# A change to a kernel

A Trainium2 kernel in raw Bass. Each change is traced through the code before it is run; then its result is given, and at the end why.

## The inputs

From the reference program:

~~~python
D_MODEL = 1024
BATCH = 1
SEQ = 256
DEPTH = 2
N_MIXERS = 2
Q_BLOCK = 128
ROPE_THETA = 10000.0
NORM_EPS = 1e-6
DIFF_HEAD_DIM = 64
DIFF_HEADS = D_MODEL // (2 * DIFF_HEAD_DIM)
DIFF_QK_WIDTH = DIFF_HEADS * 2 * DIFF_HEAD_DIM
DIFF_V_DIM = 2 * DIFF_HEAD_DIM
DIFF_V_WIDTH = DIFF_HEADS * DIFF_V_DIM
MLA_NOPE = 128
MLA_ROPE = 64
MLA_QK_DIM = MLA_NOPE + MLA_ROPE
MLA_V = 128
MLA_HEADS = D_MODEL // MLA_V
MLA_Q_LORA = 3 * D_MODEL // 8
MLA_KV_LORA = D_MODEL // 4
MLA_A_WIDTH = MLA_Q_LORA + MLA_KV_LORA + MLA_ROPE
N_GROUPS = 8
EXPERTS_PER_GROUP = 8
N_EXPERTS = N_GROUPS * EXPERTS_PER_GROUP
TOP_K = 2
EXPERT_FF = D_MODEL // 4
DEPTH_2 = 1
HEAD_DIM = 64
N_HEADS_SWA = D_MODEL // (2 * HEAD_DIM)
N_KV_SWA = max(1, N_HEADS_SWA // 4)
N_HEADS_FOX = D_MODEL // (2 * HEAD_DIM)
WINDOW = 128
BLOCK = 128
D_FF = ((8 * D_MODEL // 3 + 127) // 128) * 128
CONV_WIDTH = 3
EPS = 1e-6
NEG = -1e30
Q_A = N_HEADS_SWA * HEAD_DIM
KV_A = N_KV_SWA * HEAD_DIM
F_B = N_HEADS_FOX
def setup_inputs(seed=0):
    out = dict(first_inputs(seed))
    for name, value in second_inputs(seed + 1).items():
        if name != "x":
            out[name + "_2"] = value
    return out
def setup_inputs(seed=0):
    import zlib
    import numpy as np
    out = dict(_drawn_inputs(seed))
    spreads = {}
    factors = {'diff_lambda_k2': 4.106,
     'mla_q_a_norm': 5.603,
     'mla_kv_a_norm': 2.992,
     'mla_q_norm': 7.694,
     'mla_k_norm': 5.313,
     'moe_b_group': 3.882,
     'moe_b_expert': 3.93,
     'b_ada_2': 3.371,
     'g_attn_2': 7.717,
     'b_f_2': 3.42,
     'sinks_2': 170.309,
     'g_mlp_2': 4.803,
     'conv_b_2': 8.0}
    for name, (base, spread) in spreads.items():
        noise = np.random.default_rng([zlib.crc32(name.encode()), seed]).standard_normal(out[name].shape)
        drawn = base * np.exp(spread * noise) if base else spread * noise
        out[name] = __import__('jax').numpy.asarray(drawn.astype(out[name].dtype))
    for name, factor in factors.items():
        out[name] = (out[name] * factor).astype(out[name].dtype)
    return out
~~~

## The kernel

This version passes the check below. Parts that the changes do not touch are left out, as marked.

~~~python
import math
from contextlib import ExitStack
import numpy as np
import concourse.bass as bass
from concourse import mybir
ALU = mybir.AluOpType
ACT = mybir.ActivationFunctionType
F32 = mybir.dt.float32
I32 = mybir.dt.int32
AX = mybir.AxisListType.X
P = 128
S = 256
TT = S // P
D = 1024
DC = D // P
# ... lines 16 to 18 left out
NB = 512
RING = 12
UNIT = 2048
# ... lines 22 to 36 left out
HEADS = 8
ROT = 64
MLA_Q, MLA_KV, MLA_QK, NOPE = 384, 256, 192, 128
# ... lines 40 to 44 left out
class Kind:
    def __init__(self, experts, cap):
        self.experts, self.cap, self.step = experts, cap, experts * (cap + 1)
# ... lines 48 to 75 left out
    before = (np.arange(P)[:, None] < np.arange(P)[None, :]).astype(np.float32)
# ... lines 77 to 81 left out
def build(nc, t, out):
    with ExitStack() as ctx:
        def sb(name, shape, dt=F32):
            return ctx.enter_context(nc.sbuf_tensor(name, shape, dt))
        class Signal:
            def __init__(self, handle, base=0):
                self.sem, self.base = handle, base
# ... lines 89 to 93 left out
        def shared(kind, total):
            if kind not in counted_up:
                counted_up[kind] = [ctx.enter_context(nc.semaphore(kind)), 0]
            signal = Signal(*counted_up[kind])
            counted_up[kind][1] += total
            return signal
# ... lines 100 to 103 left out
        A = sb("A", [P, 8192])
# ... lines 105 to 113 left out
        ident, ones, before = at["ident"], at["ones"], at["before"]
# ... lines 115 to 139 left out
        modrow = sb("modrow", [P, NB])
# ... lines 141 to 143 left out
        bank = [ctx.enter_context(nc.psum_tensor(f"bank{i}", [P, NB], F32)) for i in range(8)]
# ... lines 145 to 147 left out
        unit_done = sem("unit_done")
        dve_step, pool_step = sem("dve_step"), sem("pool_step")
        class Steps:
            def __init__(self, signal):
                self.count_sem, self.n, self.eng = signal, 0, None
# ... lines 153 to 164 left out
        def plan(view, src):
            cursor[0] += 1
            return take((cursor[0] - 1) % RING, view, src)
        def plan_experts():
            base = len(units)
            from_ring = [(cursor[0] + k) % RING for k in range(RING)]
            first = [RING + 2, RING + 3, RING, RING + 1] + from_ring[0:11] + [RING + 4, RING + 5, RING + 6, from_ring[11]]
# ... lines 172 to 176 left out
        def slot(u):
            s = units[u][2]
            if s < RING:
                return ring[:, s, :]
            s -= RING
            return BC[:, s * UNIT:(s + 1) * UNIT] if s < IN_BC else A[:, (s - IN_BC) * UNIT:(s - IN_BC + 1) * UNIT]
        def load_unit(sp, u):
            view, src, s, nth, earlier = units[u]
            if earlier is not None:
                sp.wait_ge(*unit_done(earlier + 1))
            sp.dma_start(view(slot(u)), src).then_inc(unit_full[s].sem, 16)
# ... lines 188 to 191 left out
        def norm_stage(tile_ready, gain, shift=None, extra=(), late_root=False):
            st = Stage()
# ... lines 194 to 276 left out
        def keep_warm(pe, b, width, times=1):
            for _ in range(times):
                nc.tensor.matmul(bank[b][:, 0:width], ident, konst[:, P:P + width], start=True, stop=True)
        class OutStage:
            def __init__(self, blocks, add_to, heads_norm=None, gain=None):
                self.blocks, self.add_to, self.heads_norm, self.gain = blocks, add_to, heads_norm, gain
                self.summed, self.added = shared("block_summed", 2), shared("block_added", 2 * TT)
                self.turned = shared("turn_done", 4)
                self.out_v, self.out_a = shared("turn_out_v", TT), shared("turn_out_a", TT)
# ... lines 286 to 320 left out
            def product(self, pe, n):
                for u, view, cn, _ in self.blocks[n][1]:
# ... lines 323 to 328 left out
                    i.then_inc(unit_done.sem, 1)
            def add(self, dve, tt, n):
                if tt == 0:
                    dve.wait_ge(*self.summed(n + 1))
                else:
                    dve.wait_ge(*unit_done(self.blocks[n][1][-1][0] + 1))
                self.add_to(tt, n, bank[2 * (1 - tt) + n][:, :]).then_inc(self.added.sem, 1)
            def ready(self, eng, tt):
                eng.wait_ge(*self.added(2 * (tt + 1)))
            def tensor(self, pe, i, heads_ready):
                if self.heads_norm:
                    if i == HEADS - 1:
                        self.turn_heads(pe, 0, 0, heads_ready)
                    if i == HEADS + 2:
                        self.turn_heads(pe, 0, 1, heads_ready)
                    counts = (2, 2, 0, 2, 2, 2, 1, 1)
                else:
                    if i == HEADS:
                        self.turn_heads(pe, 0, 0, heads_ready)
                        self.turn_heads(pe, 0, 1, heads_ready)
                    counts = (0, 2, 2, 2, 2, 2, 2, 2)
                if i >= HEADS:
                    self.pieces(pe, sum(counts[:i - HEADS]), sum(counts[:i - HEADS + 1]))
                if i == 2 * HEADS - 1:
                    self.turn_heads(pe, 1, 0, heads_ready)
                    self.left = sum(counts)
# ... lines 355 to 357 left out
            def scalar(self, act, i):
                if i == (HEADS - 1 if self.heads_norm else HEADS):
                    self.evac_heads(act, 0, 0)
                if i == 2 * HEADS - 1:
                    self.evac_heads(act, 1, 0)
# ... lines 363 to 376 left out
        def project_stage(name, ready, lhs, blocks, evac, fold=None, sbanks=(0, 1, 2, 3), turn_next=None, parted=None):
            st = Stage()
            copied = shared("product_copied", TT * len(blocks))
# ... lines 380 to 383 left out
            def tensor(pe):
                for n, (w, parts) in enumerate(blocks):
                    if n >= 2:
                        pe.wait_ge(*copied(2 * (n - 1)))
                    total = sum(p[2] for p in parts)
                    for tiles in ([(0,), (1,)] if n == 0 else [(0, 1)]):
                        if n == 0:
                            ready(pe, tiles[0])
                        seen = 0
                        for u, view, cn, keep in parts:
                            split = parted if parted and n == 0 and tiles[0] == 0 and seen == 0 else None
                            if split:
                                pe.wait_ge(*split(16))
                            else:
                                unit_here(pe, u)
                            for tt in tiles:
                                for c in range(cn):
                                    if split and c == cn // 2:
                                        unit_here(pe, u)
                                    if turn_next and n == 0 and tt == 0 and seen + c == total - 2:
                                        turn_next(pe)
                                    i = nc.tensor.matmul(ps(n, tt)[:, 0:w], lhs(seen + c, tt), view(slot(u))[:, c, :],
                                                         start=(seen + c == 0), stop=(seen + c == total - 1))
                            seen += cn
                            if tiles[-1] == 1:
                                i.then_inc((unit_done if not keep else kept[0]).sem, 1)
# ... lines 410 to 416 left out
            def block_ready(eng, n):
                if n in kept_of:
                    eng.wait_ge(*kept[0](kept_of[n]))
                else:
                    eng.wait_ge(*unit_done(last_unit(n) + 1))
            def drain(eng):
                for n, (w, parts) in enumerate(blocks):
                    block_ready(eng, n)
                    for tt in range(TT):
                        evac(eng, n, tt, ps(n, tt)[:, 0:w]).then_inc(copied.sem, 1)
                    if fold:
                        fold(eng, n)
            st.tensor, st.drain, st.copied = tensor, drain, copied
            return st
        def square_units(w, ncols, order="(p c)", kc=DC, per=4, col0=0, nb=NB):
            src = w.rearrange("(p c) n -> p c n", c=kc) if order == "(p c)" else w.rearrange("(c p) n -> p c n", p=P)
            blocks = []
            for n0 in range(0, ncols, nb):
                wd = min(nb, ncols - n0)
                parts = []
                for c0 in range(0, kc, per):
                    cn = min(per, kc - c0)
                    def view(a, wd=wd, cn=cn):
                        return a[:, 0:cn * wd].rearrange("p (c n) -> p c n", c=cn)
                    u = plan(view, src[:, c0:c0 + cn, col0 + n0:col0 + n0 + wd])
                    parts.append((u, view, cn, False))
                blocks.append((wd, parts))
            return blocks
        def turn_stage(name, ready, jobs, scalar_only=False, fill_ready=None, banks=(4, 5),
                       beside=None):
            st = Stage()
            fills = [jobs[i:i + 2] for i in range(0, len(jobs), 2)]
            by_scalar = [scalar_only or f % 2 == 1 for f in range(len(fills))]
            turned, out_v, out_a = (shared("turn_done", len(fills)), shared("turn_out_v", by_scalar.count(False)),
                                    shared("turn_out_a", by_scalar.count(True)))
            def left(eng, f):
                (eng.wait_ge(*(out_a if by_scalar[f] else out_v)(by_scalar[0:f + 1].count(by_scalar[f]))))
            def tensor(pe):
                ready(pe)
                for f, fill in enumerate(fills):
                    if beside:
                        beside(pe, f)
                    if f >= len(banks):
                        left(pe, f - len(banks))
                    if fill_ready:
                        fill_ready(pe, f)
                    for k, (src, w, dst, scale) in enumerate(fill):
                        for tt in range(TT):
                            i = nc.tensor.transpose(bank[banks[f % len(banks)]][0:w, k * S + tt * P:k * S + (tt + 1) * P],
                                                    src(tt), ident)
                    i.then_inc(turned.sem, 1)
            def evac(eng, scalar):
                for f, fill in enumerate(fills):
# ... lines 470 to 472 left out
                    for k, (src, w, dst, scale) in enumerate(fill):
                        ps = bank[banks[f % len(banks)]][0:w, k * S:(k + 1) * S]
                        if scalar and scale is not None:
                            i = nc.scalar.activation(dst, ps, ACT.Identity, scale=scale)
                        elif scalar:
                            i = nc.scalar.activation(dst, ps, ACT.Copy)
                        elif scale is not None:
                            i = nc.vector.tensor_scalar(dst, ps, scale, None, ALU.mult)
                        else:
                            i = nc.vector.tensor_copy(dst, ps)
                    i.then_inc((out_a if scalar else out_v).sem, 1)
            def vector(dve):
                evac(dve, False)
            def scalar(act):
                evac(act, True)
# ... lines 488 to 494 stand in the diff
                            turned_in=pT, heads_ready=None, beside=None):
            st = Stage()
            items = TT * HEADS
            maps = len(heads[0][0])
            outs = 1 if mix else maps
            scored, masked, maxed = (shared("head_scored", maps * items), shared("head_masked", maps * items),
                                     shared("head_maxed", TT * sink))
            exped, mixed, turned = (shared("head_exped", items), shared("head_mixed", items if mix else 0),
                                    shared("head_turned", items))
            copied, summed, stored = (shared("head_copied", items), shared("head_summed", items),
                                      shared("head_stored", items))
# ... lines 506 to 513 left out
            def tensor(pe):
                ready(pe)
                def score(i):
# ... lines 517 to 519 left out
                    if beside:
                        beside.keys_ready(pe, i)
                    for m in range(maps):
                        pairs = heads[h][0][m]
# ... lines 524 to 527 left out
                def turn(i):
                    tt, h, w = place(i)
                    pe.wait_ge(*(mixed if mix else exped)(i + 1))
                    if i >= 1:
                        pe.wait_ge(*copied(i))
                    for m in range(outs):
                        for j in range(tt + 1):
                            x = nc.tensor.transpose(turn_bank[:, m * w + j * P:m * w + (j + 1) * P],
                                                    SC[:, i % 3, m, j * P:(j + 1) * P], ident)
                    x.then_inc(turned.sem, 1)
                def sum_v(i):
                    tt, h, w = place(i)
                    pe.wait_ge(*copied(i + 1))
                    if i >= 1:
                        pe.wait_ge(*stored(i))
                    dv_w = P // outs
                    for m in range(outs):
                        for j in range(tt + 1):
                            x = nc.tensor.matmul(out_bank[:, m * dv_w:(m + 1) * dv_w],
                                                 turned_p[:, i % 3, m * w + j * P:m * w + (j + 1) * P], heads[h][1](j, m),
# ... lines 548 to 550 left out
                    score(i)
                if filler:
                    filler.tensor(pe, 0)
                if beside:
                    beside.tensor(pe, 0)
                for i in range(items):
                    turn(i)
                    if i + ahead < items:
# ... lines 559 to 565 stand in the diff
                    out.tensor(pe, i, heads_out)
                    sum_v(i)
                out.tensor_end(pe, heads_out)
            def heads_out(eng, tt, g):
                if heads_ready:
                    heads_ready(eng, tt, g)
                else:
                    eng.wait_ge(*stored(HEADS * tt + 4 * g + 4))
            def vector(dve):
# ... lines 575 to 590 left out
                def weigh(i):
# ... lines 592 to 595 left out
                    if i >= 3:
                        dve.wait_ge(*stored(i - 2))
                    dv.done(nc.vector.reciprocal(rden[:, i % 3, 0:maps], den[:, i % 3, 0:maps]))
                    if mix:
# ... lines 600 to 605 left out
                def store(i):
# ... lines 607 to 615 left out
                    x.then_inc(stored.sem, 1)
# ... lines 617 to 631 left out
            def scalar(act):
                def exps(i):
                    tt, h, w = place(i)
                    if h < sink:
                        act.wait_ge(*maxed(sink * tt + h + 1))
                    for m in range(maps):
                        if h >= sink:
                            act.wait_ge(*masked(maps * i + m + 1))
                        x = nc.scalar.activation(SC[:, i % 3, m, 0:w], SC[:, i % 3, m, 0:w], ACT.Exp, scale=-1.0,
                                                 bias=nmax[:, i % 3, m:m + 1], accum_out=den[:, i % 3, m:m + 1])
                    if h < sink:
                        x = nc.scalar.activation(dsink[:, i % 3, :], dsink[:, i % 3, :], ACT.Exp)
                    x.then_inc(exped.sem, 1)
                def copy(i):
                    tt, h, w = place(i)
                    act.wait_ge(*turned(i + 1))
                    if i >= 3:
                        act.wait_ge(*summed(i - 2))
                    nc.scalar.activation(turned_p[:, i % 3, 0:outs * w], turn_bank[:, 0:outs * w],
                                         ACT.Copy).then_inc(copied.sem, 1)
                exps(0)
                exps(1)
                for i in range(items):
                    copy(i)
                    if i + 2 < items:
                        exps(i + 2)
                    if filler and i < HEADS:
                        filler.scalar(act, i)
                    if beside:
                        beside.scalar(act, i)
                    if squares and i >= 1:
                        act.wait_ge(*stored(i))
                        squares(act, i - 1)
                    out.scalar(act, i)
                if squares:
                    act.wait_ge(*stored(items))
                    squares(act, items - 1)
            def done(eng):
                eng.wait_ge(*stored(items))
# ... lines 671 to 712 left out
        first = sem("first")
# ... lines 714 to 723 left out
        n1 = norm_stage(lambda eng, tt: eng.wait_ge(*x_in[tt](16 * (2 - tt))), gains[:, 0, 0, :], extra=[(first, N_FIRST)],
# ... lines 725 to 762 left out
        p1_sq, p1_ss, p1_rs = shared("head_sq", 8), shared("head_ss", 8), shared("head_rs", 8)
        sq1 = hn[:, 0, :].rearrange("p (b n) -> p b n", b=2)
        rot1 = hn[:, 1, :].rearrange("p (b n) -> p b n", b=2)
        def square_qk(act, n):
            if n >= 4:
                return
            for tt in range(TT):
                j = 2 * n + tt
                act.wait_ge(*p1.copied(j + 1))
                if j >= 2:
                    act.wait_ge(*p1_ss(j - 1))
                nc.scalar.activation(sq1[:, j % 2, :], qk_rows[:, tt, n * NB:(n + 1) * NB], ACT.Square).then_inc(p1_sq.sem, 1)
# ... lines 775 to 785 left out
        def rope_vector(dve):
            for n in range(4):
                for tt in range(TT):
                    j = 2 * n + tt
                    x = qk_rows[:, tt, n * NB:(n + 1) * NB].rearrange("p (g d) -> p g d", d=ROT)
# ... lines 791 to 805 left out
                po.done(nc.gpsimd.tensor_scalar(stat[:, 96:104], stat[:, a:a + 8], 1.0 / ROT, EPS, ALU.mult, ALU.add))
                nc.gpsimd.tensor_tensor(stat[:, b:b + 8], stat[:, 96:104], half[:, 0:8], ALU.pow).then_inc(p1_rs.sem, 1)
        qkT = BC[:, 0:8192].rearrange("p (j s) -> p j s", s=S)
        jobs = []
        for h in range(HEADS):
            for qk in range(2):
                jobs.append((lambda tt, c0=qk * D + h * P: qk_rows[:, tt, c0:c0 + P], P, qkT[:, 2 * h + qk, :], None))
        def t1_ready(pe):
# ... lines 814 to 831 stand in the diff
                        pe.wait_ge(*self.copied(g - self.g0))
# ... lines 833 to 839 stand in the diff
                    if c < DC - 1:
                        continue
                    j = g - self.g0
                    act.wait_ge(*unit_done(u + 1))
                    if g > 0:
                        act.wait_ge(*self.stored(16 * j))
                    nc.scalar.activation(modrow[:, :], self.bank[:, :], ACT.Copy).then_inc(self.copied.sem, 1)
                    act.wait_ge(*self.copied(j + 1))
                    act.dma_start(mod_dram[g * UNIT:(g + 1) * UNIT].rearrange("(q n) -> q n", q=4),
                                  modrow[0:P:32, :]).then_inc(self.stored.sem, 16)
            def bank_read(self, eng):
# ... lines 851 to 863 stand in the diff
                a, b = m * ROT, (m + 1) * ROT
                return [(lambda tt: qkT[a:b, 2 * h, tt * P:(tt + 1) * P], lambda k0, k1: qkT[a:b, 2 * h + 1, k0:k1])]
            return [part(0), part(1)], lambda kt, m: v_rows[:, kt, h * P:(h + 1) * P]
        n_sq, n_rs, n_out = shared("sum_sq", TT * HEADS), shared("sum_rs", TT * HEADS), shared("sum_out", 4)
        sub_sq = BC[:, 9728:9728 + 2 * P].rearrange("p (t d) -> p t d", t=2)
        def a1_ready(pe):
            t1.ready(pe)
            pe.wait_ge(*set_up(1))
            pe.wait_ge(*p1.copied(12))
        def causal_bias(i, m, dve):
# ... lines 874 to 880 left out
        def sub_norm(dve, tt, g):
            first = HEADS * tt + 4 * g
            dve.wait_ge(*n_rs(first + 4))
            o = hn[:, tt, 4 * g * P:(4 * g + 4) * P].rearrange("p (h d) -> p h d", d=P)
            nc.vector.tensor_tensor(o, o, stat[:, 80 + first:84 + first].unsqueeze(2).broadcast_to([P, 4, P]),
# ... lines 886 to 892 left out
        def add_x(tt, n, ps):
            xs = X[:, tt, n * NB:(n + 1) * NB]
# ... lines 895 to 897 left out
        o1 = OutStage(square_units(t["diff_w_out"][0], D, order="(c p)"), add_x, sub_norm, subln)
        a1 = attention_stage("a1", a1_ready, [diff_head(h) for h in range(HEADS)], ROT ** -0.5, causal_bias, o1,
                             filler=cond1, mix=True, squares=sub_squares,
                             heads_ready=lambda eng, tt, g: eng.wait_ge(*n_out(2 * tt + g + 1)))
        def moe(layer, name, x_ready, x_free, rows_free, slots_free, filler, after_norm=None):
            st = Stage()
            nrm = norm_stage(x_ready, gains[:, 1, layer, :], late_root=True)
            st.norm = nrm
            gain = gains[:, 1, layer, :]
            table_in, logits, gexp, gexp_in = (shared("table_in", 48), shared("logits", 1), shared("gexp", 2),
                                               shared("gexp_in", 1))
            picked, counted, ranked = shared("picked", 1), shared("counted", 2), shared("ranked", 1)
            rank_spread, ordered = shared("rank_spread", 1), shared("ordered", 1)
            diagonal, replicated, overflow = shared("diagonal", 1), shared("replicated", 1), shared("overflow", 1)
            one_hot, gathered = shared("one_hot", BLOCKS), shared("gathered", 2 * BLOCKS)
            tokens_v, tokens_a = shared("tokens_v", BLOCKS), shared("tokens_a", BLOCKS)
            exped, hid_ready, h_turned = (shared("gate_exped", BLOCKS), shared("hid_ready", BLOCKS),
# ... lines 915 to 990 left out
            def tensor(pe):
# ... lines 992 to 1060 left out
                def block(b, m, kind, following, i=None):
                    n, u0 = kind.experts, base + m
                    def here(u):
                        s, nth = units[u][2:4]
                        pe.wait_ge(*unit_full[s](16 * nth if i is None else i * (16 * LOOPED) + 16 * nth))
# ... lines 1066 to 1068 left out
                    for part in range(2):
                        for q in range(n):
                            here(u0 + part * n + q)
                        next(g).then_inc(unit_done.sem, n)
# ... lines 1073 to 1094 left out
                    next(g).then_inc(unit_done.sem, n)
# ... lines 1096 to 1151 left out
            def vector(dve):
# ... lines 1153 to 1266 left out
                def block(b, m, kind, following, i=None):
# ... lines 1268 to 1272 left out
                    if following is not None:
# ... lines 1274 to 1277 left out
                        make_hot(pair_iota if following is PAIR else quad_iota, col_now, P, wait).then_inc(one_hot.sem, 1)
# ... lines 1279 to 1290 left out
                    else:
                        wait(nc.vector.tensor_scalar(row_now, pair_row if kind is PAIR else quad_row, float(first_col(b)),
# ... lines 1293 to 1297 left out
                    nc.vector.tensor_copy(yrow[:, 0:NB], SIDE[0][:, :]).then_inc(rows_v.sem, 1)
# ... lines 1299 to 1303 left out
                with dve.If(over > 0):
# ... lines 1305 to 1324 left out
                    with dve.Fori(0, E) as e:
                        with dve.Fori(0, WINDOWS) as k:
# ... lines 1327 to 1343 left out
                            nc.vector.tensor_copy(f_rows_at[:, NB:D], SIDE[1][0:CAP, :]).then_inc(f_rows.sem, 1)
            def scalar(act):
                for tt in range(TT):
                    act.wait_ge(*nrm.rooted(tt + 1))
                    nc.scalar.activation(tokens_by_channel[:, tt, :, :], X[:, tt, :].rearrange("p (j c) -> p c j", c=DC),
                                         ACT.Copy, scale=nrm.rstd[:, tt:tt + 1]).then_inc(hn_ready.sem, 1)
                act.wait_ge(*gexp_in(1))
                nc.scalar.activation(g_dist, g_dist, ACT.Exp).then_inc(gexp.sem, 1)
                nc.scalar.activation(e_dist, e_dist, ACT.Exp).then_inc(gexp.sem, 1)
                nc.scalar.activation(stat[:, 9:10], half[:, 0:1], ACT.Copy).then_inc(f_down.sem, 1)
                def tokens(b):
                    act.wait_ge(*gathered(2 * b + 2))
                    for c in range(4, DC):
                        i = nc.scalar.activation(xg[:, c, :], TOKENS[1][:, (c - 4) * P:(c - 3) * P], ACT.Identity,
                                                 scale=gain[:, c:c + 1])
                    i.then_inc(tokens_a.sem, 1)
                def copy_hidden(rows):
                    return nc.scalar.activation(hidT[:, :, 0:rows],
                                                HID[:, 0:2 * P].rearrange("p (c n) -> p c n", c=2)[:, :, 0:rows], ACT.Copy)
                def block(b, m, kind, following, i=None):
                    act.wait_ge(*after_gates(m, kind))
                    nc.scalar.activation(eb[:, 0, :], GATE[:, 0:FF], ACT.Exp, scale=-1.0).then_inc(exped.sem, 1)
                    if i is None and b == 0:
                        filler.scalar(act, 7)
                    act.wait_ge(*h_turned(b + 1))
                    copy_hidden(P).then_inc(hT_ready.sem, 1)
                    if following is not None:
                        tokens(b + 1)
                    act.wait_ge(*after_down(m, kind))
                    nc.scalar.activation(yrow[:, NB:D], SIDE[1][:, :], ACT.Copy).then_inc(rows_a.sem, 1)
                tokens(0)
                first_blocks(block)
                with act.Fori(0, QUADS - 1) as i:
                    block(i + 3, i * 12 + 24, QUAD, QUAD, i)
                block(BLOCKS - 1, 3 * E - 12, QUAD, None)
                act.wait_ge(*overflow(1))
                over = act.value_load(over_i[0:1, 0:1], min_val=0, max_val=S)
                with act.If(over > 0):
                    with act.Fori(0, E * WINDOWS) as n:
                        act.wait_ge(*f_up(n + 1))
                        nc.scalar.activation(eb[0:CAP, 0, :], GATE[0:CAP, 0:FF], ACT.Exp, scale=-1.0).then_inc(f_exp.sem, 1)
                        act.wait_ge(*f_turned(n + 1))
                        copy_hidden(CAP).then_inc(f_hT.sem, 1)
            def sync(sp):
                def load(m, w, expert, i=None):
                    u = base + m
                    s, earlier = units[u][2], units[u][4]
                    if earlier is not None:
                        sp.wait_ge(*unit_done(earlier + 1 if i is None else i * (12 * PER) + (earlier + 1)))
                    expert_src = w[bass.ds(expert, 1), :, :].rearrange("e (p c) n -> p (e c n)", p=P)
                    sp.dma_start(slot(u), expert_src).then_inc(unit_full[s].sem, 16)
# ... lines 1395 to 1460 left out
        n2 = norm_stage(m1.ready, gains[:, 0, 1, :], late_root=True)
        A_WIDTH = MLA_Q + MLA_KV + ROT
        def copy_a(eng, n, tt, ps):
            n2.have_root(eng)
            return nc.scalar.activation(hn[:, tt, n * NB:n * NB + ps.shape[1]], ps, ACT.Copy, scale=n2.rstd[:, tt:tt + 1])
        pe_zeroed = sem("pe_zeroed")
        a_sq, a_rs = shared("sum_sq", 4), shared("sum_rs", 2)
        a_parts = [(0, MLA_Q), (MLA_Q, MLA_Q + MLA_KV)]
        def latent_scalar(act, k):
            a, b = a_parts[k]
            act.wait_ge(*pa.copied(2 * k + 2))
# ... lines 1472 to 1474 left out
        pa = project_stage("pa", n2.tile, hT_lhs, square_units(t["mla_w_a"][0], A_WIDTH), copy_a, latent_scalar,
# ... lines 1476 to 1484 left out
        t3 = turn_stage("t3", lambda pe: pe.wait_ge(*pa.copied(2)),
# ... lines 1486 to 1488 left out
                        fill_ready=lambda pe, f: pe.wait_ge(*pa.copied(2 if f == 0 else 4)))
        q_l = A[:, 0:3072].rearrange("p (t h d) -> p t h d", t=TT, h=HEADS)
        k_l = A[:, 3072:6144].rearrange("p (t h d) -> p t h d", t=TT, h=HEADS)
        v_l = A[:, 6144:8192].rearrange("p (t h d) -> p t h d", t=TT, h=HEADS)
        def copy_q(eng, n, tt, ps):
            eng.wait_ge(*a_rs(1))
            return nc.scalar.activation(q_l[:, tt, 2 * n:2 * n + 2, :], ps.rearrange("p (h d) -> p h d", h=2), ACT.Copy,
                                        scale=stat[:, 448 + tt:449 + tt])
        def copy_kv(eng, n, tt, ps):
# ... lines 1498 to 1500 left out
            nc.scalar.activation(k_l[:, tt, 2 * n:2 * n + 2, 0:NOPE], kv[:, :, 0:NOPE], ACT.Copy, scale=r)
            return nc.scalar.activation(v_l[:, tt, 2 * n:2 * n + 2, :], kv[:, :, NOPE:], ACT.Copy, scale=r)
        pq = project_stage("pq", lambda pe, tt: t3.ready(pe), lambda c, tt: cT[:, c, tt * P:(tt + 1) * P],
                           square_units(t["mla_w_qb"][0], 1536, kc=3, per=3, nb=2 * MLA_QK), copy_q,
                           lambda act, n: heads_scalar(act, (2 * n, 2 * n + 1)))
        kv_src = t["mla_w_kvb"][0].rearrange("(p c) n -> p c n", c=2)
        kv_blocks = []
        for n in range(2):
            u = plan(lambda a: a.rearrange("p (c n) -> p c n", c=2), kv_src[:, :, n * 1024:(n + 1) * 1024])
            for hf in range(2):
                kv_blocks.append((NB, [(u, lambda a, hf=hf: a.rearrange("p (c n) -> p c n", c=2)[:, :, hf * NB:(hf + 1) * NB],
# ... lines 1512 to 1517 stand in the diff
                   for n in range(4) for tt in range(TT)]
        L_HEADS = 2
        l_spare = (hn[:, :, :].rearrange("p t d -> p (t d)"), hT[:, :, :].rearrange("p c s -> p (c s)"))
        def l_squares(j):
            return l_spare[j % 2][:, 0:L_HEADS * MLA_QK].rearrange("p (h d) -> p h d", h=L_HEADS)
        def heads_scalar(act, items):
            for j in items:
                x, qk, tt = l_items[j]
                act.wait_ge(*l_pe(2))
                act.wait_ge(*(pkv if qk else pq).copied(j % 8 // 2 * 2 + 2))
# ... lines 1528 to 1530 left out
        pkv = project_stage("pkv", q_left, lambda c, tt: cT[:, 3 + c, tt * P:(tt + 1) * P], kv_blocks, copy_kv,
                            lambda act, n: heads_scalar(act, (8 + 2 * n, 9 + 2 * n)))
        def heads_gpsimd(pool):
            for j in range(len(l_items)):
# ... lines 1535 to 1537 left out
                po.done(nc.gpsimd.tensor_scalar(mean, stat[:, a:a + n], 1.0 / MLA_QK, EPS, ALU.mult, ALU.add))
                nc.gpsimd.tensor_tensor(stat[:, b:b + n], mean, half[:, 0:n], ALU.pow).then_inc(l_rs.sem, 1)
        def heads_vector(dve):
            for tt in range(TT):
                nc.vector.tensor_copy(k_l[:, tt, :, NOPE:], hn[:, tt, MLA_Q + MLA_KV:A_WIDTH].unsqueeze(1)
# ... lines 1543 to 1564 left out
        peT = BC[:, 16 * S:32 * S].rearrange("p (h k s) -> p h k s", h=HEADS, k=2)
        def l_turn(name, x, k, **how):
            jobs = []
            for h in range(HEADS):
                jobs.append((lambda tt, h=h: x[:, tt, h, 0:NOPE], P, nopeT[:, h, k, :], mla_gain[:, 5 + k:6 + k]))
                jobs.append((lambda tt, h=h: x[:, tt, h, NOPE:], ROT, peT[0:ROT, h, k, :], None))
            return turn_stage(name, lambda pe: pe.wait_ge(*l_qk(8 * k + 8)), jobs, **how)
        def condition(pe, first, last):
# ... lines 1573 to 1588 stand in the diff
            nc.gpsimd.memset(BC[ROT:P, 16 * S:32 * S], 0.0).then_inc(pe_zeroed.sem, 1)
        def l_turned(pe):
            pe.wait_ge(*pe_zeroed(1))
            t4q.ready(pe)
            t4k.ready(pe)
        def latent_head(h):
# ... lines 1595 to 1620 stand in the diff
        MOD = (0, 1, 3, 4)
        def conditioning_gpsimd(pool):
            cond3.ready(pool)
            for k, m in enumerate(MOD):
                pool.dma_start(modc[:, k, :], mod_dram[m * D:(m + 1) * D].rearrange("(p c) -> p c", c=DC)
                               ).then_inc(mod_in.sem, 16)
                pool.dma_start(b_cols[:, k, :], t["b_ada_2"][m * D:(m + 1) * D].rearrange("(p c) -> p c", c=DC)
                               ).then_inc(mod_in.sem, 16)
# ... lines 1629 to 1636 left out
        n3 = norm_stage(m2.ready, modc[:, 1, :], shift=modc[:, 0, :], extra=[(mod_ready, 1)])
# ... lines 1638 to 1642 left out
        def z_unit(col):
            return plan(wide_unit, in_src[:, :, col:col + 2 * P])
        z_blocks = square_units(t["w_in_2"], 264, col0=VB + 2 * P)
        z_blocks.append((2 * P, [(z_unit(VB), wide_unit, DC, False)]))
        kv_unit = z_unit(KA)
        z_blocks.append((P, [(kv_unit, lambda a: wide_unit(a)[:, :, P:], DC, True)]))
        z_at = (VB + 2 * P, VB, VA)
        def copy_z(eng, n, tt, ps):
            return nc.scalar.activation(z[:, tt, z_at[n]:z_at[n] + ps.shape[1]], ps, ACT.Copy)
# ... lines 1652 to 1660 left out
        def channel_block(pe, f, b):
            u = turned_units[f]
            unit_here(pe, u)
            w = wide_unit(slot(u))
# ... lines 1665 to 1667 left out
            if f == 0 or b == 1:
                i.then_inc(unit_done.sem, 1)
        def channels_tensor(pe):
            for f in range(5):
                if f < 4:
                    pe.wait_ge(*pz.copied(4 if f < 2 else 6))
# ... lines 1674 to 1680 left out
            def tensor(self, pe, i):
                if i < 4:
                    f = 5 + i // 2
                    if i % 2 == 0:
                        z_left(pe, f - 4 if f == 5 else 4)
                    channel_block(pe, f, i % 2)
                elif i < HEADS:
                    keep_warm(pe, 3, 2 * P)
            def scalar(self, act, i):
                if i == 0:
                    channels_evac(act, 5)
# ... lines 1692 to 1700 left out
        def channels_evac(eng, f):
            eng.wait_ge(*unit_done(turned_units[f] + 1))
# ... lines 1703 to 1729 left out
        def forget_vector(dve):
            dve.wait_ge(*pz.copied(2))
# ... lines 1732 to 1776 left out
        def z_ready(pe):
            pe.wait_ge(*pz.copied(6))
# ... lines 1779 to 1781 left out
        SWA_PAIRS = HEADS // 2
        def head_pair(h):
            k0 = h // 2 if h < SWA_PAIRS else 2 + h - SWA_PAIRS
# ... lines 1785 to 1822 left out
        def gate_gpsimd(pool, k):
            m = (2, 5)[k]
            pool.dma_start(gate_rows[k], mod_dram[m * D:(m + 1) * D].partition_broadcast(P)).then_inc(gate_in[k].sem, 16)
            pool.dma_start(gate_bias[k], t["b_ada_2"][m * D:(m + 1) * D].partition_broadcast(P)).then_inc(gate_in[k].sem, 16)
# ... lines 1827 to 1868 left out
        def mlp_tensor(pe):
# ... lines 1870 to 1889 left out
            for n in range(2 * PAIRS):
# ... lines 1891 to 1896 left out
                i.then_inc(unit_done.sem, 1)
# ... lines 1898 to 1912 left out
        def mlp_scalar(act):
            for j in range(PAIRS):
                for h in range(2):
                    n = 2 * j + h
                    act.wait_ge(*unit_done(up_units[j][h] + 1))
                    if j >= 2:
                        act.wait_ge(*raw_used(n - 3))
                    nc.scalar.activation(raw[:, j % 2, h, :], bank[n % 4][:, :], ACT.Copy).then_inc(raw_copied.sem, 1)
# ... lines 1921 to 1959 left out
        last_sq, last_rs, result = shared("sum_sq", 2), shared("sum_rs", 2), sem("result")
# ... lines 1961 to 2014 left out
        def _(act):
            act.dma_start(ident, t["constants"][:, 0:P]).then_inc(x_in[0].sem, 16)
# ... lines 2017 to 2029 left out
            pkv.drain(act)
# ... lines 2031 to 2045 left out
        def _(dve):
            dv.eng = dve
            nc.vector.memset(pT[:, 0:NB], 0.0).then_inc(cleared.sem, 1)
# ... lines 2049 to 2060 left out
            t4k.vector(dve)
            a2.vector(dve)
            close_vector_late(dve, o2, m2.norm)
# ... lines 2064 to 2072 left out
        def _(pe):
            pe.wait_ge(*cleared(1))
            def multiply_cleared():
                nc.tensor.matmul(bank[3][:, :], pT[:, 0:P], pT[:, 0:NB], start=True, stop=True)
# ... lines 2077 to 2081 left out
            t1.tensor(pe)
            a1.tensor(pe)
            close_tensor(pe, o1, m1.norm)
            m1.tensor(pe)
            close_tensor_short(pe, m1, n2)
            pa.tensor(pe)
            t3.tensor(pe)
            pq.tensor(pe)
# ... lines 2090 to 2096 stand in the diff
            close_tensor_short(pe, m2, n3)
            pz.tensor(pe)
            channels_tensor(pe)
            a3.tensor(pe)
            close_tensor(pe, o3, n4)
            mlp_tensor(pe)
INPUTS = ["x", "attn_norm", "ffn_norm", "diff_w_in", "diff_q_norm", "diff_k_norm", "diff_lambda_q1",
          "diff_lambda_k1", "diff_lambda_q2", "diff_lambda_k2", "diff_subln", "diff_w_out", "mla_w_a",
          "mla_q_a_norm", "mla_kv_a_norm", "mla_w_qb", "mla_w_kvb", "mla_q_norm", "mla_k_norm", "mla_w_out",
# ... lines 2106 to 2108 left out
def kernel(**inputs):
# ... lines 2110 to 2120 left out
    out = nc.dram_tensor("out_0", (1, S, D), F32, kind="ExternalOutput").ap()
# ... lines 2122 to 2124 left out
~~~

## The check

Each version is built for the chip and then run in the instruction-level simulator with its race detector on. The run must end, and the outputs must be finite and agree with the reference within bounds. A version can fail by a data race, a semaphore race, a deadlock, NaN or inf, wrong values, a read of memory that it has not written, or a refusal by the build. The simulator fills memory that was never written with NaN and refuses most reads of bytes that still belong to an earlier tile. The race detector takes semaphore waits and drains, with what follows from them, as order. Queue order serves between TensorE's matmuls and transposes, except in the row-tile case below; on another engine it does not order a compute instruction's write after an earlier compute instruction's read, whatever the distance. It also counts as data races, when nothing orders them, two engines on one PSUM bank and 32-partition quadrant, reads included; two matmuls from different row tiles of one tiling mode into one bank and quadrant; and two Pool instructions in which different Q7 cores both read or both write the same 16 partitions, the cores being counted from each operand's start partition. A wait on an engine's compute instruction covers its earlier compute instructions. Most reads of SBUF or PSUM bytes last written under another tensor's name are refused, padding included.

## Change 1, to the kernel above

~~~diff
--- before.py
+++ after.py
@@ -488,7 +488,7 @@
             def done(eng):
                 eng.wait_ge(*out_v(by_scalar.count(False)))
                 eng.wait_ge(*out_a(by_scalar.count(True)))
-            st.tensor, st.vector, st.scalar, st.ready = tensor, vector, scalar, done
+            st.tensor, st.vector, st.scalar, st.ready, st.left = tensor, vector, scalar, done, left
             return st
         SC = BC[:, 8192:8192 + 6 * S].rearrange("p (b m s) -> p b m s", b=3, m=2)
         def attention_stage(name, ready, heads, scale, bias, out, filler=None, mix=False, sink=0, squares=None,
@@ -559,7 +559,7 @@
                         score(i + ahead)
                     if filler and i + 1 < HEADS:
                         filler.tensor(pe, i + 1)
-                    if filler and i == (HEADS + 2 if mix else HEADS):
+                    if filler and i == HEADS + 2:
                         filler.bank_read(pe)
                     if beside:
                         beside.tensor(pe, i + 1)
@@ -814,18 +814,30 @@
             pe.wait_ge(*p1_qk(1))
         t1 = turn_stage("t1", t1_ready, jobs)
         class Conditioning:
-            def __init__(self, g0, g1, heads, at_bank):
-                self.bank = bank[at_bank]
+            def __init__(self, g0, g1, heads, at_bank, first=DC):
+                self.bank = self.early_bank = bank[at_bank]
                 w = t["w_ada_2"].rearrange("(p c) n -> p c n", c=DC)
                 total = g1 - g0
                 self.jobs = [[] for _ in range(heads)]
                 self.copied = shared("mod_copied", total)
+                self.carried, self.first = shared("mod_carried", 1), first
                 self.stored = shared("mod_stored", 16 * total)
                 self.total, self.g0 = total, g0
-                for k in range(total * DC):
-                    g, c = g0 + k // DC, k % DC
-                    u = plan(lambda a: a, w[:, c, g * UNIT:(g + 1) * UNIT])
-                    self.jobs[k * heads // (total * DC)].append((g, c, u))
+                def plan_units(k0, k1):
+                    for k in range(k0, k1):
+                        g, c = g0 + k // DC, k % DC
+                        u = plan(lambda a: a, w[:, c, g * UNIT:(g + 1) * UNIT])
+                        self.jobs[k * heads // (total * DC)].append((g, c, u))
+                plan_units(0, total * DC if first == DC else first)
+                self.plan_rest = lambda: plan_units(first, DC)
+            def carry_over(self, pe, to_bank):
+                pe.wait_ge(*self.carried(1))
+                self.bank = to_bank
+                nc.tensor.matmul(to_bank[:, :], ident, modrow[:, :], start=True, stop=False)
+            def carry(self, act):
+                act.wait_ge(*unit_done(self.jobs[self.first - 1][-1][2] + 1))
+                act.wait_ge(*self.stored(0))
+                nc.scalar.activation(modrow[:, :], self.early_bank[:, :], ACT.Copy).then_inc(self.carried.sem, 1)
             def tensor(self, pe, h):
                 for g, c, u in self.jobs[h]:
                     if c == 0 and g > self.g0:
@@ -833,7 +845,7 @@
                     unit_here(pe, u)
                     for q in range(4):
                         i = nc.tensor.matmul(self.bank[32 * q:32 * q + 32, :], cond_c[:, c:c + 1].broadcast_to([P, 32]),
-                                             slot(u)[:, q * NB:(q + 1) * NB], start=(c == 0), stop=(c == DC - 1))
+                                             slot(u)[:, q * NB:(q + 1) * NB], start=(c == 0), stop=(c in (self.first - 1, DC - 1)))
                     i.then_inc(unit_done.sem, 1)
             def scalar(self, act, h):
                 for g, c, u in self.jobs[h]:
@@ -851,13 +863,6 @@
                 eng.wait_ge(*self.copied(self.total))
             def ready(self, eng):
                 eng.wait_ge(*self.stored(16 * self.total))
-        class KeepWarm:
-            def tensor(self, pe, h):
-                keep_warm(pe, 1, NB)
-            def bank_read(self, pe):
-                pass
-            def scalar(self, act, h):
-                pass
         cond1 = Conditioning(0, 1, HEADS, 3)
         def diff_head(h):
             def part(m):
@@ -1512,6 +1517,15 @@
                                         2, hf == 0)]))
         def q_left(pe, tt):
             pe.wait_ge(*pq.copied(8))
+        cond3 = Conditioning(2, 3, 8, 7, first=5)
+        class Carried:
+            def tensor(self, pe, i):
+                pass
+            def bank_read(self, pe):
+                pe.wait_ge(*cond3.carried(1))
+            def scalar(self, act, i):
+                if i == 3:
+                    cond3.carry(act)
         l_sq, l_ss, l_rs = shared("head_sq", 16), shared("head_ss", 16), shared("head_rs", 16)
         l_pe, l_qk = sem("l_pe"), sem("l_qk")
         l_items = [(x[:, tt, 2 * n:2 * n + 2, :], qk, tt) for qk, x in enumerate((q_l, k_l))
@@ -1573,16 +1587,15 @@
             for h in range(first, last):
                 cond3.tensor(pe, h)
         def beside_queries(pe, f):
-            if f == 2:
-                pe.wait_ge(*pkv.copied(8))
-                condition(pe, 0, 4)
+            if f == 3:
+                condition(pe, 0, 3)
+            if f == 6:
+                condition(pe, 3, 4)
         def beside_keys(pe, f):
-            if f == 0:
-                condition(pe, 4, 6)
-            if f == 2:
-                t4q.ready(pe)
-        t4q = l_turn("t4q", q_l, 0, scalar_only=True, beside=beside_queries)
-        t4k = l_turn("t4k", k_l, 1, banks=(6, 7, 4, 5), beside=beside_keys)
+            if f < 3:
+                t4q.left(pe, 5 + f)
+        t4q = l_turn("t4q", q_l, 0, scalar_only=True, banks=(4, 5, 6), beside=beside_queries)
+        t4k = l_turn("t4k", k_l, 1, banks=(6, 4, 5), beside=beside_keys)
         def rotary_zero_gpsimd(pool):
             m1.ready(pool, 1)
             pool.wait_ge(*n2.rooted(TT))
@@ -1595,26 +1608,30 @@
             pairs = [(lambda tt, x=x: x[:, h, 0, tt * P:(tt + 1) * P], lambda k0, k1, x=x: x[:, h, 1, k0:k1])
                      for x in (nopeT, peT)]
             return [pairs], lambda kt, m: v_l[:, kt, h, :]
-        cond3 = Conditioning(2, 3, 8, 3)
-        class Stored:
-            def tensor(self, pe, i):
-                pass
+        o2 = OutStage(square_units(t["mla_w_out"][0], D, order="(c p)"), add_x)
+        a2 = attention_stage("a2", l_turned, [latent_head(h) for h in range(HEADS)], MLA_QK ** -0.5, causal_bias, o2,
+                             filler=Carried())
+        cond3.plan_rest()
+        class InHead:
+            def tensor(self, pe, k):
+                if k == 0:
+                    cond3.carry_over(pe, bank[1])
+                elif k in (1, 4, 6):
+                    cond3.tensor(pe, {1: 5, 4: 6, 6: 7}[k])
+                else:
+                    keep_warm(pe, 0, NB)
             def bank_read(self, pe):
                 cond3.bank_read(pe)
-            def scalar(self, act, i):
-                if i == 2:
-                    cond3.scalar(act, 7)
-        o2 = OutStage(square_units(t["mla_w_out"][0], D, order="(c p)"), add_x)
-        a2 = attention_stage("a2", l_turned, [latent_head(h) for h in range(HEADS)], MLA_QK ** -0.5, causal_bias, o2,
-                             filler=Stored())
+            def scalar(self, act, k):
+                cond3.scalar(act, 7)
         m2_base = len(units)
         def rows_turned(eng):
             t4q.ready(eng)
             t4k.ready(eng)
         first_half_2, second_half_2 = scored_by(a2, 1, HEADS + 3), scored_by(a2, 1, 2 * HEADS - 1)
         m2 = moe(1, "m2", o2.ready, a2.ready, rows_turned,
-                 [(m, rows_turned) for m in range(4, 12)] +
-                 [(0, first_half_2), (2, first_half_2), (1, second_half_2), (3, second_half_2)], KeepWarm(), lambda pool: conditioning_gpsimd(pool))
+                 [(m, rows_turned) for m in range(4, 9)] +
+                 [(0, first_half_2), (2, first_half_2), (1, second_half_2), (3, second_half_2)], InHead(), lambda pool: conditioning_gpsimd(pool))
         m2_units = (m2_base, m2_base + 3 * E)
         mod_in, mod_ready = sem("mod_in"), sem("mod_ready")
         b_cols = stat[:, 256:288].rearrange("p (k c) -> p k c", k=4)
@@ -2090,7 +2107,7 @@
             pkv.tensor(pe)
             t4q.tensor(pe)
             t4k.tensor(pe)
-            condition(pe, 6, 8)
+            condition(pe, 4, 5)
             a2.tensor(pe)
             close_tensor(pe, o2, m2.norm)
             m2.tensor(pe)
~~~

### Trace

1. Hunks in order.
- `turn_stage` exports `left`.
- In attention stages without `mix`, `filler.bank_read` moves to `i == HEADS + 2`.
- `Conditioning` gains `first`, `early_bank`, a `mod_carried` signal, split planning, `carry_over` (PE: modrow into a new bank) and `carry` (ACT: bank into modrow). `stop` also becomes true at `first - 1`.
- `KeepWarm` is removed. `cond3` is built earlier, on bank 7 with `first=5`, and `Carried` is added.
- `t4q` takes banks (4,5,6) and `t4k` takes (6,4,5). The `beside` functions change, and the waits `pkv.copied(8)` and `t4q.ready` go.
- `Stored` is removed. `plan_rest` runs after `o2`. `InHead` uses bank 1 and warms bank 0. The `slots_free` list becomes m 4..8.
- The tail `condition(pe, 6, 8)` becomes `condition(pe, 4, 5)`.

2. Turn banks. Each of `t4q` and `t4k` has 16 jobs and 8 fills. `t4q` fills 0..7 use banks 4,5,6,4,5,6,4,5, and fill 3 waits `left(0)`. `t4k` fill 0 takes bank 6, last used by t4q fill 5. Fill 1 takes bank 4 (t4q fill 6), and fill 2 takes bank 5 (t4q fill 7). `t4q.left(pe, 5 + f)` waits for exactly fills 5, 6 and 7. From fill 3 on, `left(pe, f - len(banks))` covers t4k's own reuse. The removed `t4q.ready` is thereby replaced.

3. Removed `pkv.copied(8)`. It protected bank 3, one of pkv's possible banks, from conditioning matmuls. These now go to bank 7. Later score matmuls start behind `l_turned`, whose `t4k.ready` waits on ACT evacuations issued after `pkv.drain(act)`. A wait on those covers the drain, so this removal opens nothing visible.

4. Unit order. For `cond3`, total is 1 and heads is 8, so `k * 8 // 8` gives one unit per job. Jobs 0..4 are planned before o2's four units and jobs 5..7 after them. PE consumes 0..2 at t4q f=3, 3 at f=6 and 4 after t4k. It then consumes o2 through `close_tensor`, and 5, 6 and 7 at InHead k=1, 4 and 6. Consumption matches plan order, provided the left-out moe head calls the filler with k=0..7. The total number of ring takes is unchanged (5+4+3 = 12).

5. Accumulation. Is the partial sum kept? c=0 starts with `start=True`, and the four q values fill all 128 partitions of bank 7. `carry` copies the bank to `modrow`. The identity matmul with `start=True` rewrites all of bank 1, and c=5..7 with `start=False` add onto it. The Trainium skill's PSUM page says to put a nonzero seed through the PE (an identity matmul with `first_mm`) or to add it after evacuation, and this one goes through the PE. For cond1, `first - 1` equals `DC - 1`, so its flags do not change. The values would be right once the carry is signalled.

6. modrow writers. `carry` waits `self.stored(0)`, meaning all stores of earlier Conditionings. It also waits for unit_done of job 4, consumed before `a2.tensor`. The final copy in `scalar` waits for unit 7, later on PE than the identity matmul that reads modrow. Both modrow overwrites are ordered.

7. The new semaphore. What value does `carried(1)` demand? The constructor executes, for every object:
`self.carried, self.first = shared("mod_carried", 1), first`
and `shared` does:
`signal = Signal(*counted_up[kind])`, then `counted_up[kind][1] += total`.
The handle is one semaphore per kind, and `base` is the running total of promised increments. `cond1 = Conditioning(0, 1, HEADS, 3)` comes first: base 0, promising 1. cond3 is a later construction, so its base is at least 1. If the unseen conditioning of group 1 is another `Conditioning`, the base is 2.

8. Does anyone deliver cond1's promised increment? The only line that increments this semaphore is in `carry`: `.then_inc(self.carried.sem, 1)`. Its only printed caller is `Carried.scalar`, `if i == 3: cond3.carry(act)`. cond1 is a1's filler directly, and its `scalar(act, h)` never calls `carry`. With `first=DC` it has nothing to carry. The semaphore therefore reaches 1 in all.

9. The body of `Signal.__call__` is left out. Could it ignore the base? The other uses show the count must include it. `shared("head_mixed", items if mix else 0)` and `shared("head_maxed", TT * sink)` promise nothing where nothing is incremented, and `turn_stage` passes `by_scalar.count(...)`. `self.stored(0)` only makes sense as the base. So `carried(1)` is (sem, base + 1), at least 2.

10. Follow the run. In a2, ACT at i=3 passes its waits, runs the copy and raises mod_carried from 0 to 1. PE proceeds through i=0..9. At i = HEADS + 2 = 10, `filler.bank_read(pe)` executes `pe.wait_ge(*cond3.carried(1))`, at least 2 against a value of 1. PE has not issued `sum_v(10)`, so `stored(11)` never arrives on DVE, and later turns never reach ACT. No other engine calls `carry`. `carry_over` in the m2 head would need the same value. The stall is permanent.

11. Remaining places. Whether a2 uses bank 7 before ACT's i=3 is decided in left-out lines 506 to 513. Whether bank 0 is free in the moe head, and bank 1 until block 0, also rests on left-out lines. For m=13 and 14, the expert loads wait on cond3 units 5 and 6, which the moe head consumes. No printed line makes that head depend on those loads. `modrow` is written by ACT before the PE reads it.

12. Weighing. The certain fault is the over-reserved `mod_carried`: each Conditioning promises one increment and only cond3 gives one, so PE waits for at least 2 with 1 available. This holds on every schedule. The bank questions are only possible faults, resting on unseen lines. The forecast is a hang in the second attention at i=10.

Verdict before the run: it deadlocks (chance of passing: 4 in 100).

### Result

The version deadlocked.

~~~text
DeadlockException: Deadlock detected!
simulate(): machine quiescent with 6 timeline(s) still parked — deadlock:
  The program has branches, so an instruction said to be still to come may never run.
  Core 0: PE is stuck at I-7649 (EventSemaphore, just before kernel.py:317): mod_carried (Sem146) is 1 and must be >= 3. Everything found on this core that adds to it has run; ACT I-2822 (Activation, kernel.py:840) is the last in program order.
  Core 0: PL is stuck at I-2067 (DMACopy, kernel.py:1432): head_stored (Sem161) is 26 and must be >= 32. DVE I-4415 (TensorScalarPtr, kernel.py:611) would add 1, but DVE is stuck at it; 21 more instructions would add to it.
  Core 0: ACT is stuck at I-2861 (EventSemaphore, just before kernel.py:650): head_turned (Sem158) is 27 and must be >= 28. PE I-7661 (Matmult, kernel.py:535) would add 1, but comes 9 instructions after I-7649, where PE is stuck; 20 more instructions would add to it.
  Core 0: SP is stuck at I-958 (EventSemaphore, just before kernel.py:1399): head_scored (Sem153) is 46 and must be >= 48. PE I-7664 (Matmult, kernel.py:525) would add 1, but comes 11 instructions after I-7649, where PE is stuck; 33 more instructions would add to it.
  Core 0: DVE is stuck at I-4415 (TensorScalarPtr, kernel.py:611): head_summed (Sem160) is 26 and must be >= 27. PE I-7657 (Matmult, kernel.py:546) would add 1, but comes 6 instructions after I-7649, where PE is stuck; 21 more instructions would add to it.
~~~

## Trying a fix

Steps 7, 8 and 10 found it: PE needs `mod_carried` >= 3, two idle promises plus one; ACT I-2822 gives only 1. Only a split object may reserve. Likely also, `scalar`, written before PE's `carry_over`, still names bank 7; that early read of changing state is mended too.

~~~diff
--- before.py
+++ after.py
@@ -821,5 +821,5 @@
                 self.jobs = [[] for _ in range(heads)]
                 self.copied = shared("mod_copied", total)
-                self.carried, self.first = shared("mod_carried", 1), first
+                self.carried, self.first = shared("mod_carried", 1 if first < DC else 0), first
                 self.stored = shared("mod_stored", 16 * total)
                 self.total, self.g0 = total, g0
@@ -856,5 +856,6 @@
                     if g > 0:
                         act.wait_ge(*self.stored(16 * j))
-                    nc.scalar.activation(modrow[:, :], self.bank[:, :], ACT.Copy).then_inc(self.copied.sem, 1)
+                    final_bank = self.early_bank if self.first == DC else bank[1]
+                    nc.scalar.activation(modrow[:, :], final_bank[:, :], ACT.Copy).then_inc(self.copied.sem, 1)
                     act.wait_ge(*self.copied(j + 1))
                     act.dma_start(mod_dram[g * UNIT:(g + 1) * UNIT].rearrange("(q n) -> q n", q=4),
~~~

With no promise from unsplit objects, cond3's base is 0 and the one increment meets `carried(1)` in both PE waits. The final copy reads bank 1 whatever order the engine bodies are traced in. Faults hidden by the hang may remain: use of banks 7, 0 and 1 beside left-out code, and GPSIMD's `cond3.ready`, which now depends on a copy in block 0 of the second expert layer. These leave a real risk. Chance of passing: 62 in 100.

The patched version passed the check.

The run confirms that both edits together end the deadlock and give right values (the patched version was not run on a chip). The patch cures the fault and gives up no overlap and no part of the change. No run tested the bank edit alone, and the trace order that the try called likely rests on left-out lines. `bank[1]` now stands in two places, `final_bank` and `InHead`'s `carry_over` call, which have to stay alike.

## Why change 1 failed

`shared` gives each `Signal` a base equal to the increments promised before it on one semaphore, so a wait on a signal counts the promises made before that signal too, and here, with one increment in all, `carried(1)` can be met only when those have been delivered. The rule comes from the code: `counted_up[kind][1] += total` runs when the object is built, whether or not it ever calls `carry`. Before the change no such semaphore existed, and one bank held the whole sum.

A chip would be harmed too: the wait is a real semaphore wait that no instruction satisfies, and the Trainium skill's page on debugging hangs lists unsatisfiable waits as a cause of hangs.

The bank edit rests on a second rule: `self.bank` is read when an engine's body is traced, not when the instruction runs. `carry_over` changes it only while the PE body is traced. If the ACT body is traced first, `scalar` names bank 7 on any schedule. No run showed that fault by itself.

The trace in hindsight. The forecast of a hang at i = 10 was right. Steps 7 to 10 decided it: the promise of 1 per object, the single incrementer, and the wait. The message settles the open base in step 7 as 2, and bears out the semantics that step 9 inferred from the left-out `Signal.__call__`.

Step 5 is in doubt at "The values would be right once the carry is signalled". The ACT body stands before the PE body, so `cond3.scalar(act, 7)` is likely traced while `self.bank` is still bank 7, and would copy that instead of bank 1, where the sum ends. The failing version stopped before it could show this, and the patched version names bank 1 outright.

Steps 4 and 11 rested partly on left-out moe and attention lines. The pass of the patched version shows that the banks and the unit order raise no fault under the check.

To carry over. When a change adds a counted signal to a class built several times on one shared semaphore, check that every object which reserves increments delivers them before a wait on a signal built later on that semaphore must be met. When it also changes an attribute while one engine's code is traced, check what another engine's earlier-traced code read from it.
